# A change to a kernel

A Trainium2 kernel in raw Bass. Each change is traced through the code before it is run; then its result is given, and at the end why.

## The inputs

From the reference program:

~~~python
D_MODEL = 1024
BATCH = 1
SEQ = 256
DEPTH = 2
NSA_HEADS = 8
NSA_GROUPS = 2
NSA_HPG = NSA_HEADS // NSA_GROUPS
NSA_DK = 64
NSA_DV = 64
CMP_BLOCK = 32
CMP_STRIDE = 16
SLC_BLOCK = 64
N_SELECT = 16
WINDOW = 512
MLA_HEADS = 8
MLA_NOPE = 64
MLA_ROPE = 32
MLA_V = 64
MLA_Q_RANK = 384
MLA_KV_RANK = 256
ROPE_THETA = 10000.0
D_FF = 2816
N_MOD = 9
Q_BLOCK = 128
NORM_EPS = 1e-6
IN_SPLITS = (
    NSA_HEADS * NSA_DK,
    NSA_GROUPS * NSA_DK,
    NSA_GROUPS * NSA_DV,
    NSA_GROUPS * NSA_DK,
    NSA_GROUPS * NSA_DV,
    NSA_GROUPS * NSA_DK,
    NSA_GROUPS * NSA_DV,
    3 * NSA_HEADS,
    MLA_Q_RANK,
    MLA_KV_RANK,
    MLA_ROPE,
    2 * D_MODEL,
)
IN_TOTAL = sum(IN_SPLITS)
DEPTH_2 = 1
CONV_WIDTH = 512
CONV_K = 3
N_HEADS = 8
HEAD_DIM = 64
ATTN_WIDTH = N_HEADS * HEAD_DIM
N_GROUPS = 4
EXPERTS_PER_GROUP = 8
N_EXPERTS = N_GROUPS * EXPERTS_PER_GROUP
TOP_K_IN_GROUP = 2
D_EXPERT = 256
EPS = 1e-6
_drawn_inputs = setup_inputs
def setup_inputs(seed=0):
    out = dict(first_inputs(seed))
    for name, value in second_inputs(seed + 1).items():
        if name != "x":
            out[name + "_2"] = value
    return out
def setup_inputs(seed=0):
    import zlib
    import numpy as np
    out = dict(_drawn_inputs(seed))
    spreads = {}
    factors = {'cmpk_pe': 4.185,
     'mla_q_norm': 8.0,
     'mla_kv_norm': 8.0,
     'norm1_w_2': 5.949,
     'b_forget_2': 35.576,
     'q_norm_w_2': 56.18,
     'k_norm_w_2': 54.486,
     'norm2_w_2': 26.826,
     'b_router_group_2': 39.31,
     'b_router_expert_2': 52.04}
    for name, (base, spread) in spreads.items():
        noise = np.random.default_rng([zlib.crc32(name.encode()), seed]).standard_normal(out[name].shape)
        drawn = base * np.exp(spread * noise) if base else spread * noise
        out[name] = __import__('jax').numpy.asarray(drawn.astype(out[name].dtype))
    for name, factor in factors.items():
        out[name] = (out[name] * factor).astype(out[name].dtype)
    return out
~~~

## The kernel

This version passes the check below. Parts that the changes do not touch are left out, as marked.

~~~python
import numpy as np
from contextlib import ExitStack
import concourse.bass as bass
from concourse import mybir
F32 = mybir.dt.float32
F32R = mybir.dt.float32r
BF16 = mybir.dt.bfloat16
ALU = mybir.AluOpType
ACT = mybir.ActivationFunctionType
AX = mybir.AxisListType
P = 128
S = 256
T = S // P
D = 1024
KD = D // P
DEPTH = 2
# ... lines 17 to 19 left out
F_UNIT = 256
D_FF = 2816
FFN_UNITS = D_FF // F_UNIT
# ... lines 23 to 31 left out
BLK = 2048
UNIT = 3 * BLK
MIX_IN_UNITS, MERGE_UNITS = 6, 3
LAYER_UNITS = 2 * FFN_UNITS + MIX_IN_UNITS + MERGE_UNITS
HYB_IN_UNITS = 7
HYB_U0 = DEPTH * LAYER_UNITS
MOE_U0 = HYB_U0 + HYB_IN_UNITS + MERGE_UNITS
# ... lines 39 to 44 stand in the diff
C_CQ, C_CKV, C_KR, C_GN, C_KC, C_KS, C_KW, C_Q, C_V = 0, 384, 640, 672, 696, 952, 1080, 1208, 1720
PROJ = C_V
MIX_COLS = 1976
U2_COLS = MIX_COLS - 2 * 768
UQ_OFF = 3520
HYB_QKV = 1536
# ... lines 51 to 58 stand in the diff
SLOPES = [2.0 ** (-8.0 * (h + 1) / HEADS) for h in range(HEADS)]
CHAIN_PER_LAYER = 64
def program(nc, stream, experts, ada, consts, vecs, layer_vecs, cmp_w1, fnorm, x_in, out):
    ctx = ExitStack()
    with ctx:
# ... lines 64 to 71 left out
        uT_hi = sb("uT_hi", [P, KD, S], F32R)
        uT_lo = sb("uT_lo", [P, KD, S], F32R)
        gate_bc = sb("gate_bc", [P, D])
        ada_w = sb("ada_w", [P, 2, KD, ADA_COLS])
        ada_sum = sb("ada_sum", [P, ADA_COLS])
        cst = sb("cst", [P, K_ALL])
        vec = sb("vec", [P, V_ALL])
# ... lines 79 to 110 left out
        ss, ms, sq, rstd = stat[:, 0:2], stat[:, 2:4], stat[:, 4:6], stat[:, 6:8]
# ... lines 112 to 118 left out
        xn, uTf, diag = at(0, T, D), at(2048, KD, S), at(4096, KD, P)
        first_w = [ada_w[:, 0], ada_w[:, 1]] + [at(5120 + i * KD * ADA_COLS, KD, ADA_COLS) for i in range(3)]
        act_g, hid = at(6144, T, F_UNIT), at(6656, T, F_UNIT)
# ... lines 122 to 148 left out
        fn_bc = at(8192, D)
# ... lines 150 to 177 left out
        usf = [at(2048 + i * D, KD, P) for i in range(EXPERT_GROUPS)]
        us_hi = [rat(1024, KD, P), uT_hi[:, :, 0:P], uT_hi[:, :, P:S], rat(1024, KD, P)]
        us_lo = [rat(2048, KD, P), uT_lo[:, :, 0:P], uT_lo[:, :, P:S], rat(2048, KD, P)]
# ... lines 181 to 185 left out
        ACC, GU, HT, MOD = bank[0:4], bank[4:6], bank[6], bank[7]
# ... lines 187 to 198 left out
        x_ready, ss_done, ms_done, sq_done = sem("x_ready"), sem("ss_done"), sem("ms_done"), sem("sq_done")
        rstd_done, xn_done = sem("rstd_done"), sem("xn_done")
# ... lines 201 to 203 left out
        gu0_done, silu_done, h_done = sem("gu0_done"), sem("silu_done"), sem("h_done")
# ... lines 205 to 247 left out
        def gate_place(i, k):
            at_ = 3 * UNIT + BLK + (i * KD + k) * 512
# ... lines 250 to 252 left out
        def expert_place(half, odd, j, order):
# ... lines 254 to 257 left out
            return raw[:, (r - 3) * BLK:(r - 2) * BLK], landed[r - 3], (MOE_U0 + turn_) * 16 + 16
# ... lines 259 to 264 left out
        def _(sp):
            sp.dma_start(cst[:, :], consts).then_inc(cst_landed, 16)
            sp.dma_start(vec[:, :], vecs).then_inc(cst_landed, 16)
            for st in range(ADA_STEPS):
# ... lines 269 to 274 left out
                if st >= ADA_STEPS - 3:
                    j = st - (ADA_STEPS - 3)
                    sp.dma_start(raw[:, j * BLK:(j + 1) * BLK], stream[j]).then_inc(landed[j], 16)
            def load_stream(first, end):
                with sp.Fori(first, end) as i:
                    for r in range(3):
                        sp.wait_ge(split_done, i * 3 + r - 2)
                        sp.dma_start(raw[:, r * BLK:(r + 1) * BLK], stream[i * 3 + r]).then_inc(landed[r], 16)
            def load(half, odd, i, j, at_, order=LAST_BEHIND, again=True):
# ... lines 284 to 291 left out
            def load_rest(half, n, at_):
                with sp.Fori(0, n // 2 - 1) as i:
# ... lines 294 to 303 left out
            sp.wait_ge(mod_step, STAGES * ADA_STEPS + 1)
# ... lines 305 to 311 left out
            with sp.If(sp.value_load(further[0:1, 1:2], min_val=0, max_val=1) > 0):
                load_first(EXPERTS // 2, first_block, True)
                load_rest(EXPERTS // 2, PER_GROUP, first_block)
                sp.wait_ge(x_ready, 2 * (3 * DEPTH + 5))
            sp.wait_ge(x_ready, 2 * (3 * DEPTH + 4))
# ... lines 317 to 319 left out
        def _(pool):
            first_pair = ADA_STEPS // 2
            def load(n, slot):
                pool.dma_start(ada_w[:, slot], ada[n]).then_inc(ada_landed[slot], 16)
            def step(pair, slot, c0, ahead):
# ... lines 325 to 328 left out
                nc.gpsimd.tensor_tensor(w, w, c_act[:, c0:c0 + 8].unsqueeze(2).to_broadcast([P, KD, ADA_COLS]),
# ... lines 330 to 340 left out
            pool.wait_ge(mod_step, ADA_STEPS + 1)
            load(ADA_STEPS, 0)
            load(ADA_STEPS + 1, 1)
            pool.wait_ge(c_ready, 1)
            c2_pair, end_pair = DEPTH * 3 * ADA_STEPS // 2, STAGES * ADA_STEPS // 2
            with pool.Fori(first_pair, c2_pair) as pair:
                for slot in range(2):
                    step(pair, slot, 0, True)
            with pool.Fori(c2_pair, end_pair - 1) as pair:
# ... lines 350 to 354 left out
        def _(act):
            def split(u, js, order=IN_LINE):
                for j in js:
                    r = (order[j] + 3) % 3
                    act.wait_ge(landed[r], (u + (order[j] - r) // 3) * 16 + 16)
                    act.wait_ge(used[j], u + 1)
                    act.activation(w_hi[:, j * BLK:(j + 1) * BLK], raw[:, r * BLK:(r + 1) * BLK], ACT.Copy).then_inc(hi_done, 1)
            def expert_split(half, odd, js, order=LAST_BEHIND):
                for j in js:
# ... lines 364 to 366 left out
                    act.activation(w_hi[:, j * BLK:(j + 1) * BLK], place, ACT.Copy).then_inc(hi_done, 1)
            def rms_squares(q, late=None):
                for t in range(T):
                    act.wait_ge(x_ready, 2 * q + t + 1)
                    act.activation(xn[:, t], x[:, t], ACT.Square, accum_out=ss[:, t:t + 1]).then_inc(ss_done, 1)
                    act.wait_ge(ms_done, 2 * q + t + 1)
                    act.activation(sq[:, t:t + 1], ms[:, t:t + 1], ACT.Sqrt).then_inc(sq_done, 1)
                    if late is not None:
                        split(late, (t,))
            def norm(q, n, late=None):
                rms_squares(q, late)
                act.wait_ge(mod_ready, n + 1)
                for b in range(4):
                    if b % 2 == 0:
                        act.wait_ge(uT_psum, 4 * n + b + 2)
                        for k in (2 * b + 2, 2 * b + 3):
                            e = act.activation(uTf[:, k], ACC[b + 1][:, (k % 2) * S:(k % 2) * S + S], ACT.Identity,
                                               scale=modf[:, 8 + k:9 + k], bias=modf[:, k:k + 1])
                        e.then_inc(uTf_done_a, 1)
                        act.wait_ge(uTf_done_v, 2 * n + b // 2 + 1)
                    else:
                        act.wait_ge(uTf_done_a, 2 * n + b // 2 + 1)
                    act.activation(uT_hi[:, 2 * b:2 * b + 2], uTf[:, 2 * b:2 * b + 2], ACT.Copy).then_inc(uT_hi_done, 1)
                for h, g in enumerate((HT, GU[1])):
                    act.wait_ge(gate_psum, 2 * n + h + 1)
                    act.activation(gate_bc[:, h * 512:(h + 1) * 512], g[:, :], ACT.Copy).then_inc(gate_ready, 1)
            def silu(u, f):
                act.wait_ge(gu0_done, f + 1)
                act.activation(act_g[:, 0], GU[0][:, 0:F_UNIT], ACT.Silu).then_inc(silu_done, 1)
                act.wait_ge(used[1], u + 2)
                act.activation(act_g[:, 1], GU[1][:, 0:F_UNIT], ACT.Silu).then_inc(silu_done, 1)
            def h_split(f):
                act.wait_ge(hT_psum, f + 1)
                act.activation(hT_hi[:, :, :], HT[:, :].rearrange("p (f s) -> p f s", f=2), ACT.Copy).then_inc(hT_hi_done, 1)
            def ffn(u0, f0, n):
                split(u0 + 1, (0,), LAST_BEHIND)
# ... lines 403 to 415 stand in the diff
                split(u0 + 2, (0,))
                for b in range(4):
                    act.wait_ge(yT_psum, 4 * m + b + 1)
# ... lines 419 to 440 left out
            act.activation(c_act[:, :], vec[:, V_C:V_C + 16], ACT.Silu).then_inc(c_ready, 1)
            for j in range(2):
                act.wait_ge(landed[j], 16)
                act.activation(w_hi[:, j * BLK:(j + 1) * BLK], raw[:, j * BLK:(j + 1) * BLK], ACT.Copy).then_inc(hi_done, 1)
            with act.Fori(0, DEPTH) as l:
                u_mix = l * LAYER_UNITS + FFN_UNITS
                act.wait_ge(x_ready, l * 6 + 2)
                act.dma_start(lvec[:, :], layer_vecs[l]).then_inc(lvec_landed, 16)
                act.dma_start(cmpw[:, :, 0:CMP_STRIDE * DH], cmp_w1[l]).then_inc(lvec_landed, 16)
                norm(l * 3, l * 3)
                ffn(l * LAYER_UNITS, l * 2 * FFN_UNITS, FFN_UNITS)
                norm(l * 3 + 1, l * 3 + 1)
                split(u_mix, (2,))
# ... lines 454 to 517 left out
                    act.wait_ge(oT_psum, l * 4 + b + 1)
                    act.activation(oT_hi[b // 2][:, 2 * (b % 2):2 * (b % 2) + 2], bank[3 + b][:, :].rearrange("p (c s) -> p c s", c=2),
                                   ACT.Copy).then_inc(oT_hi_done, 1)
                merge(u_mix + MIX_IN_UNITS, l)
                norm(l * 3 + 2, l * 3 + 2, late=u_mix + MIX_IN_UNITS + MERGE_UNITS)
                ffn(l * LAYER_UNITS + FFN_UNITS + MIX_IN_UNITS + MERGE_UNITS, l * 2 * FFN_UNITS + FFN_UNITS, FFN_UNITS)
            q6, n6 = 3 * DEPTH, 3 * DEPTH
            act.wait_ge(x_ready, 2 * q6 + 2)
            act.dma_start(fn_bc, fnorm).then_inc(fn_landed, 16)
            rms_squares(q6)
            norm(q6 + 1, n6)
            u = HYB_U0
            split(u, (2,))
            for m in range(HYB_IN_UNITS):
                if m + 1 < HYB_IN_UNITS:
# ... lines 533 to 567 left out
            for b in range(2):
                act.wait_ge(kh_psum, b + 1)
                act.activation(kT_h[:, 2 * b:2 * b + 2], bank[2 + 2 * b][:, :].rearrange("p (c s) -> p c s", c=2), ACT.Copy,
                               scale=vec[:, V_KN:V_KN + 1]).then_inc(kh_ready, 1)
# ... lines 572 to 579 left out
            norm(q6 + 2, n6 + 1)
# ... lines 581 to 595 left out
            def picks_out(n, tiles):
# ... lines 597 to 602 left out
                act.activation(sparse_w[:, 0:tiles], GU[1][:, 64:64 + tiles * PER_GROUP].rearrange("p (i e) -> p i e", i=tiles),
# ... lines 604 to 607 left out
            def sparse_unit(half, odd, first=False, last=False):
                if not first:
                    sparse_h_split(half * 2 + (MOE_F0 + odd - 1))
                if not last:
                    expert_split(*after(half, odd), (0,))
                act.wait_ge(used[1], half * 2 + (MOE_U0 + odd + 2))
                act.activation(act_g[:, 0], GU[0][:, 0:F_UNIT], ACT.Silu).then_inc(silu_done, 2)
                if not last:
                    expert_split(*after(half, odd), (1,))
                expert_split(half, odd, (2,), IN_LINE if last else LAST_BEHIND)
# ... lines 618 to 622 left out
            def expert_group(n, beside, first=False, last=False):
# ... lines 624 to 628 left out
                with act.Fori(0, halves - 1) as i:
                    sparse_unit(i + half, 1)
                    sparse_unit(i + (half + 1), 0)
                sparse_unit(half + halves - 1, 1, last=last)
                if last:
# ... lines 634 to 655 left out
        def _(dve):
            V = nc.vector
            links = [0, 0]
            def link(ins, layer=None):
                links[0] += 1
                ins.then_inc(chain, 1)
                dve.wait_ge(chain, links[1] + links[0])
            def split(u, js, order=IN_LINE):
                for j in js:
                    b, r = slice(j * BLK, (j + 1) * BLK), (order[j] + 3) % 3
                    dve.wait_ge(hi_done, u * 3 + order[j] + 1)
                    V.tensor_tensor(w_lo[:, b], raw[:, r * BLK:(r + 1) * BLK], f32(w_hi[:, b]), ALU.subtract).then_inc(split_done, 1)
            def expert_split(half, odd, js, order=LAST_BEHIND):
                for j in js:
                    b, place = slice(j * BLK, (j + 1) * BLK), expert_place(half, odd, j, order)[0]
                    dve.wait_ge(hi_done, (half * 2 + (MOE_U0 + odd)) * 3 + (order[j] + 1))
                    V.tensor_tensor(w_lo[:, b], place, f32(w_hi[:, b]), ALU.subtract).then_inc(split_done, 1)
            def rms(q, t):
                c = slice(t, t + 1)
                dve.wait_ge(ss_done, 2 * q + t + 1)
                V.tensor_scalar(ms[:, c], ss[:, c], 1.0 / D, EPS, ALU.mult, ALU.add).then_inc(ms_done, 1)
                dve.wait_ge(sq_done, 2 * q + t + 1)
                V.reciprocal(rstd[:, c], sq[:, c]).then_inc(rstd_done, 1)
                dve.wait_ge(rstd_done, 2 * q + t + 1)
            def modulation(n, gain=None, half=1.0):
                dve.wait_ge(mod_step, n * ADA_STEPS + ADA_STEPS + 1)
                link(V.tensor_tensor(modf[:, :], MOD[:, 0:24], vec[:, bass.ds(V_BADA + n * 24, 24)], ALU.add))
                e = V.tensor_scalar(modf[:, 8:16], modf[:, 8:16], 1.0, None, ALU.add)
                if gain is not None:
                    link(e)
                    e = V.tensor_tensor(modf[:, 8:16], modf[:, 8:16], gain, ALU.mult)
                e.then_inc(mod_ready, 1)
                for k in range(KD):
                    d = V.tensor_scalar(diag[:, k], ident, modf[:, 16 + k:17 + k], half, ALU.mult, ALU.mult)
                d.then_inc(diag_done, 1)
                dve.wait_ge(mod_ready, n + 1)
            def norm_tile(q, t):
                rms(q, t)
                V.tensor_scalar(xn[:, t], x[:, t], rstd[:, t:t + 1], None, ALU.mult).then_inc(xn_done, 1)
            def norm(q, n, tiles=range(T), late=None):
                for t in tiles:
                    norm_tile(q, t)
                for b in (0, 2):
                    dve.wait_ge(uT_psum, 4 * n + b + 1)
                    for k in (2 * b, 2 * b + 1):
                        e = V.tensor_scalar(uTf[:, k], ACC[b][:, (k % 2) * S:(k % 2) * S + S], modf[:, 8 + k:9 + k], modf[:, k:k + 1],
                                            ALU.mult, ALU.add)
                    e.then_inc(uTf_done_v, 1)
                for b in range(4):
                    dve.wait_ge(uT_hi_done, 4 * n + b + 1)
                    V.tensor_tensor(uT_lo[:, 2 * b:2 * b + 2], uTf[:, 2 * b:2 * b + 2], f32(uT_hi[:, 2 * b:2 * b + 2]),
# ... lines 707 to 721 stand in the diff
                                ALU.subtract).then_inc(hT_ready, 1)
            def x_update(n, done, banks=ACC, between=lambda: None):
                for t in range(T):
                    if t == 0:
                        dve.wait_ge(first_tile, n + 1)
                    else:
                        between()
                        dve.wait_ge(*done)
                    for h in range(2):
                        m = V.tensor_tensor(upd[:, t, h], banks[2 * t + h][:, :], gate_bc[:, h * 512:(h + 1) * 512], ALU.mult)
# ... lines 732 to 750 stand in the diff
                for t in range(T):
                    dve.wait_ge(pa_psum, 2 * m + t + 1)
                    for h in range(2):
                        e = V.tensor_tensor(y[:, t, h * 512:(h + 1) * 512], gates[h][:, t], ACC[2 * t + h][:, :], ALU.mult)
# ... lines 755 to 769 left out
                following()
                split(u0 + 2, (2,))
                def rest():
                    between()
                    if more:
                        split(u0 + 3, (0,))
                x_update(stage, (used[1], u0 + 4), between=rest)
# ... lines 777 to 835 left out
            for j in range(2):
                b = slice(j * BLK, (j + 1) * BLK)
                dve.wait_ge(hi_done, j + 1)
                V.tensor_tensor(w_lo[:, b], raw[:, b], f32(w_hi[:, b]), ALU.subtract).then_inc(split_done, 1)
# ... lines 840 to 850 stand in the diff
                split(u_mix, (2,))
                split(u_mix + 1, (0, 1))
                dve.wait_ge(w_done, l * 7 + 1)
# ... lines 854 to 966 left out
                    V.tensor_tensor(oT_lo[b // 2][:, 2 * (b % 2):2 * (b % 2) + 2], bank[3 + b][:, :].rearrange("p (c s) -> p c s", c=2),
                                    f32(oT_hi[b // 2][:, 2 * (b % 2):2 * (b % 2) + 2]), ALU.subtract).then_inc(oT_ready, 1)
                dve.wait_ge(w_evac_a, l * 9 + 9)
# ... lines 970 to 986 stand in the diff
            split(u, (2,))
            for m in range(HYB_IN_UNITS):
                if m + 1 < HYB_IN_UNITS:
# ... lines 990 to 1006 left out
            V.tensor_scalar(qk_gain[:, 0:1], vec[:, V_QN:V_QN + 1], DH ** -0.5, None, ALU.mult)
            V.tensor_scalar(qk_ss, qk_ss, 1.0 / DH, EPS, ALU.mult, ALU.add).then_inc(qkn_ms, 1)
            dve.wait_ge(w_evac_a, DEPTH * 9 + 9)
            bf = vec[:, V_BF:V_BF + 8].unsqueeze(1).to_broadcast([P, T, 8])
# ... lines 1011 to 1031 left out
            for j in range(3):
                for c in range(4):
                    w = vec[:, V_CONV + 3 * c + j:V_CONV + 3 * c + j + 1]
# ... lines 1035 to 1057 left out
            merge(um, DEPTH, n6, gate_sets_h, lambda: modulation(n6 + 1, gain=vec[:, V_N2:V_N2 + 8]),
                  lambda: norm_tile(q6 + 2, 0), more=False)
            norm(q6 + 2, n6 + 1, (1,))
            def gathered(n, i):
                dve.wait_ge(us_psum, 2 * n + 2)
                for k in range(4, KD):
# ... lines 1064 to 1073 left out
            br = vec[:, V_BR:V_BR + 36].unsqueeze(1).to_broadcast([P, T, 36])
# ... lines 1075 to 1098 left out
            V.tensor_copy(g_total, GU[1][:, 0:4])
            link(V.tensor_tensor(g_cum[:, :, :], GU[1][:, 4:12].rearrange("p (t g) -> p t g", t=T), g_sel[:, :, :], ALU.mult))
# ... lines 1101 to 1128 left out
            def sparse_unit(half, odd, i, e, first=False, last=False):
                if not first:
                    sparse_h_split(half * 2 + (MOE_F0 + odd - 1))
                if not last:
                    expert_split(*after(half, odd), (0,))
                dve.wait_ge(silu_done, (half * 2 + (MOE_F0 + odd)) * 2 + 2)
                V.scalar_tensor_tensor(hid[:, 0], act_g[:, 0], sparse_w[:, i, bass.ds(e, 1)], GU[0][:, F_UNIT:2 * F_UNIT],
                                       ALU.mult, ALU.mult).then_inc(h_done, 2)
                if not last:
                    expert_split(*after(half, odd), (1,))
                expert_split(half, odd, (2,), IN_LINE if last else LAST_BEHIND)
            def expert_group(n, i, beside, first=False, last=False):
# ... lines 1141 to 1143 left out
                with dve.Fori(0, halves - 1) as e:
                    sparse_unit(e + half, 1, i, e * 2 + 1)
                    sparse_unit(e + (half + 1), 0, i, e * 2 + 2)
                sparse_unit(half + halves - 1, 1, i, PER_GROUP - 1, last=last)
                if last:
# ... lines 1149 to 1160 left out
            x_update(n6 + 1, (spread_done, 1), SPREAD)
            with dve.If(dve.value_load(further[0:1, 1:2], min_val=0, max_val=1) > 0):
# ... lines 1163 to 1172 left out
                x_update(n6 + 2, (spread_done, 2), SPREAD)
        @block.tensor
        def _(pe):
# ... lines 1176 to 1179 left out
            def need(u, seen, off, n, order=IN_LINE):
                for j in range(off // BLK, (off + n - 1) // BLK + 1):
                    if j not in seen:
                        pe.wait_ge(split_done, u * 3 + order[j] + 1)
                        seen.add(j)
            def mm3(dst, xh, xl, off, n, first, last):
                pe.matmul(dst, xh, w_hi[:, off:off + n], start=first, stop=False, skip_group_check=True)
                pe.matmul(dst, xh, w_lo[:, off:off + n], start=False, stop=False, skip_group_check=True)
                return pe.matmul(dst, xl, w_hi[:, off:off + n], start=False, stop=last, skip_group_check=True)
            def tok(t):
                return slice(t * P, (t + 1) * P)
            def ada_step(n, col, first=None):
                if first is not None:
                    pe.wait_ge(mod_ready, first)
                pe.wait_ge(ada_ready, n - ADA_STEPS + 1)
                for h in range(2):
                    m = pe.matmul(MOD[:, bass.ds(col + h, 1)], ada_sum[:, h * P:(h + 1) * P], ones[:, 0:1],
                                  start=True, stop=True, skip_group_check=True)
                m.then_inc(mod_step, 1)
            def columns(u, ncol, b0, ada_n=None, ada_c=0, stage=None, off0=0, close=(0, 1, 2), first_of=None):
                seen, n2 = set(), ncol - 512
                m = None
                for k in range(KD):
                    off = off0 + k * ncol
                    need(u, seen, off, ncol)
                    if first_of is not None and k % 2 == 0:
                        pe.wait_ge(uT_ready, 4 * first_of + k // 2 + 1)
                    for t in range(T):
                        m = mm3(bank[b0 + t][:, 0:min(512, ncol)], uT_hi[:, k, tok(t)], uT_lo[:, k, tok(t)], off, min(512, ncol),
                                k == 0, k == KD - 1)
                        if n2 > 0:
                            dst = bank[b0 + 2][:, t * n2:(t + 1) * n2]
                            m = mm3(dst, uT_hi[:, k, tok(t)], uT_lo[:, k, tok(t)], off + 512, n2, k == 0 and t == 0, k == KD - 1)
                    for j in close:
                        if k < KD - 1 and off < (j + 1) * BLK <= off + ncol:
                            m.then_inc(used[j], 1)
                    if ada_n is not None and k == 3:
                        ada_step(ada_n, ada_c, stage)
                m.then_inc(w_done, 1)
                for j in close:
                    if (j + 1) * BLK > off0 + (KD - 1) * ncol:
                        release(used[j])
                if ada_n is not None:
                    ada_step(ada_n + 1, ada_c + 2)
# ... lines 1224 to 1230 stand in the diff
                        if t == T - 1:
                            m.then_inc(uT_psum, 1)
# ... lines 1233 to 1242 stand in the diff
                    if first_of is not None and t == 1 and k == 0:
                        pe.wait_ge(gate_ready, 2 * first_of + 2)
                    m = mm3(GU[t][:, :], uT_hi[:, k, tok(t)], uT_lo[:, k, tok(t)], k * 512, 512, k == 0, k == KD - 1)
                    if k == KD - 1 and t == 0:
                        m.then_inc(gu0_done, 1)
                    if t == T - 1 and k in (3, 7):
                        m.then_inc(used[k // 4], 1)
            def turn(f):
                pe.wait_ge(h_done, f * 2 + 2)
                for t in range(T):
                    for c in range(2):
                        m = pe.transpose(HT[:, c * S + t * P:c * S + (t + 1) * P], hid[:, t, c * P:(c + 1) * P], ident)
# ... lines 1255 to 1261 stand in the diff
                                False, last and c == 1)
                    if last and (t, c) == (0, 1):
# ... lines 1264 to 1281 stand in the diff
                seen = {}
                for t in range(T):
                    pe.wait_ge(*ready[t])
                    for k, (u, off) in enumerate(chunks):
                        need(u, seen.setdefault(str(u), set()), off, D)
# ... lines 1287 to 1291 left out
            def merge(u0, m, close2):
# ... lines 1293 to 1305 left out
                for half in range(2):
                    for t in range(T):
                        for k in range(4 * half, 4 * half + 4):
                            u, off = (u1, BLK + k * D) if k < 4 else (u2, (k - 4) * D)
                            need(u, seen.setdefault(str(u), set()), off, D)
# ... lines 1311 to 1314 left out
                            for h in range(2):
                                e = mm3(ACC[2 * t + h][:, :], yT_hi[:, k, tok(t)], yT_lo[:, k, tok(t)], off + h * 512, 512, k == 0, k == KD - 1)
                            if (t, k) == (0, KD - 1):
                                e.then_inc(first_tile, 1)
                            elif t == T - 1 and k % 2 == 1:
                                e.then_inc(used[off // BLK], 1)
# ... lines 1321 to 1343 left out
            def pv_job(j0, jobs, j, v_copied):
                kind, qt, g = jobs[j]
                pe.wait_ge(pt_copied_a, j0 + j + 1)
                if v_copied is not None:
# ... lines 1348 to 1381 left out
            def turn_rows(dst, src, cols, parts=P):
                for t in range(T):
                    m = pe.transpose(dst[0:parts, t * P:(t + 1) * P], src(t, cols), ident)
# ... lines 1385 to 1390 left out
            for st in range(ADA_STEPS):
                slot = st % len(first_w)
                pe.wait_ge(first_landed[slot], 16 * (st // len(first_w)) + 16)
                for h in range(2):
                    for k in range(KD):
                        m = pe.matmul(MOD[:, 2 * st + h:2 * st + h + 1], first_w[slot][:, k, h * P:(h + 1) * P], c_act[:, k:k + 1],
                                      start=k == 0, stop=k == KD - 1, skip_group_check=True)
                m.then_inc(mod_step, 1)
            with pe.Fori(0, DEPTH) as l:
                u_mix = l * LAYER_UNITS + FFN_UNITS
                norm(l * 3, l * 3)
                ffn(l * LAYER_UNITS, l * 2 * FFN_UNITS, FFN_UNITS, l * 3, l * 3 + 1)
                norm(l * 3 + 1, l * 3 + 1)
                stage = l * 3 + 2
                for m in range(2):
                    if m == 1:
                        pe.wait_ge(gate_ready, l * 6 + 4)
                    columns(u_mix + m, 768, 3 * m, stage * ADA_STEPS + 2 * m, 4 * m, stage if m == 0 else None,
                            first_of=l * 3 + 1 if m == 0 else None)
                pe.wait_ge(w_evac_a, l * 9 + 2)
                pe.wait_ge(w_evac_v, l * 3 + 1)
                columns(u_mix + 2, U2_COLS, 0, stage * ADA_STEPS + 4, 8, close=(0,))
                src = lambda t, cols: proj[:, t, cols]
# ... lines 1414 to 1474 left out
                seen = set()
                for b in range(4):
                    for k in range(3):
                        off = UQ_OFF + k * 768 + (b % 2) * 384
                        need(u_mix + 2, seen, off, 384)
# ... lines 1480 to 1487 left out
                need(u_mix + 3, set(), 0, BLK)
# ... lines 1489 to 1524 left out
                seen = {m: set() for m in (3, 4, 5)}
                def beside(j):
# ... lines 1527 to 1530 left out
                    for i, k in GATE_CHUNKS[j]:
                        m, off = gate_place(i, k)
                        need(u_mix + m, seen[m], off, 512)
                        for t in range(T):
                            e = mm3(bank[2 + t][:, :], uT_hi[:, k, tok(t)], uT_lo[:, k, tok(t)], off, 512, k == 0, k == KD - 1)
                        if k % 4 == 3:
                            e.then_inc(used[off // BLK], 1)
                        if k == KD - 1:
                            release(w_done)
                    if j % 2 == 1:
                        ada_step(stage * ADA_STEPS + 6 + j // 2, 12 + j - 1)
# ... lines 1542 to 1551 left out
                norm(l * 3 + 2, l * 3 + 2)
                ffn(l * LAYER_UNITS + FFN_UNITS + MIX_IN_UNITS + MERGE_UNITS, l * 2 * FFN_UNITS + FFN_UNITS, FFN_UNITS, l * 3 + 2, l * 3 + 3)
            n6, u = 3 * DEPTH, HYB_U0
            norm(n6, n6 + 1)
            evac_a = [2, 4, 6, 8, 9, 10, 11]
            for m in range(HYB_IN_UNITS):
                if m == 1:
                    pe.wait_ge(gate_ready, 2 * n6 + 2)
# ... lines 1560 to 1562 left out
                columns(u + m, 768 if m < 6 else 520, 3 * (m % 2), (n6 + 1) * ADA_STEPS + 2 * m if m < 6 else None, 4 * m,
                        n6 + 1 if m == 0 else None, first_of=n6 if m == 0 else None)
# ... lines 1565 to 1603 left out
            norm(n6 + 1, n6 + 2)
            pe.wait_ge(uT_ready, 4 * n6 + 8)
            pe.wait_ge(gate_ready, 2 * n6 + 4)
            need(um + 2, set(), 2 * BLK, BLK)
            for t in range(T):
                for k in range(KD):
                    m = mm3(HT[:, 64 * t:64 * t + 36], uT_hi[:, k, tok(t)], uT_lo[:, k, tok(t)], 2 * BLK + 36 * k, 36, k == 0, k == KD - 1)
# ... lines 1611 to 1613 left out
            pe.matmul(GU[1][:, 0:4], ones, g_sel[:, 0], start=True, stop=False, skip_group_check=True)
            pe.matmul(GU[1][:, 0:4], ones, g_sel[:, 1], start=False, stop=True, skip_group_check=True)
            pe.matmul(GU[1][:, 4:8], tri[:, 0:P], g_sel[:, 0], start=True, stop=True, skip_group_check=True)
            pe.matmul(GU[1][:, 8:12], ones, g_sel[:, 0], start=True, stop=False, skip_group_check=True)
            pe.matmul(GU[1][:, 8:12], tri[:, 0:P], g_sel[:, 1], start=False, stop=True, skip_group_check=True).then_inc(count_psum, 1)
            def gather(i):
                for k in range(KD):
                    for t in range(T):
                        m = pe.matmul(bank[GATHER_BANKS[i][k // 4]][:, (k % 4) * P:(k % 4 + 1) * P], xn[:, t, k * P:(k + 1) * P], pick[:, t, i],
# ... lines 1623 to 1630 left out
            def gather_weights(tiles):
                for i in range(tiles):
                    for t in range(T):
                        m = pe.matmul(GU[1][:, 64 + i * PER_GROUP:64 + (i + 1) * PER_GROUP], pick[:, t, i], e_w[:, t],
                                      start=t == 0, stop=t == T - 1, skip_group_check=True)
                m.then_inc(sw_psum, 1)
            def sparse_gate_up(u, n, i, first=False):
                seen = set()
                for k in range(KD):
                    need(u, seen, k * 512, 512, IN_LINE if first else LAST_BEHIND)
                    if k % 4 == 0:
                        pe.wait_ge(us_ready, 2 * n + k // 4 + 1)
                    m = mm3(GU[0][:, :], us_hi[i][:, k], us_lo[i][:, k], k * 512, 512, k == 0, k == KD - 1)
                    if k in (3, 7):
                        m.then_inc(used[k // 4], 1)
            def sparse_turn(f):
                pe.wait_ge(h_done, f * 2 + 2)
                for c in range(2):
                    m = pe.transpose(HT[:, c * P:(c + 1) * P], hid[:, 0, c * P:(c + 1) * P], ident)
                m.then_inc(hT_psum, 1)
            def sparse_down(u, f, order=LAST_BEHIND, done=False, clear=False):
                pe.wait_ge(hT_ready, f + 1)
                need(u, set(), 2 * BLK, BLK, order)
                for c in range(2):
                    for h in range(2):
                        m = mm3(ACC[h][:, :], hTs_hi[:, c], hTs_lo[:, c], 2 * BLK + c * D + h * 512, 512, False, done and c == 1)
# ... lines 1657 to 1662 left out
            def spread(n, i, first, last):
                pe.wait_ge(ys_ready, n + 1)
                for t in range(T):
                    for h in range(2):
                        m = pe.matmul(SPREAD[2 * t + h][:, :], pick_T[:, i, tok(t)], y_s[n][:, h * 512:(h + 1) * 512],
                                      start=first, stop=last, skip_group_check=True)
                    if last:
                        m.then_inc(first_tile if t == 0 else spread_done, 1)
            def expert_group(n, i, beside, first=False, last=False):
# ... lines 1672 to 1684 left out
                with pe.Fori(2, PER_GROUP) as e:
# ... lines 1686 to 1688 left out
                if last:
# ... lines 1690 to 1715 left out
            with pe.If(pe.value_load(further[0:1, 1:2], min_val=0, max_val=1) > 0):
                pe.wait_ge(x_ready, 2 * (3 * DEPTH + 4))
# ... lines 1718 to 1742 left out
    half = ROPE // 2
# ... lines 1744 to 1754 left out
def kernel(**inputs):
# ... lines 1756 to 1769 left out
    def put_ffn(gate, up, down):
        gu = np.concatenate([rows(gate), rows(up)], axis=2)
        put(gu, rows(down))
    def put_merge(wa, wb, wo, tail=None):
# ... lines 1774 to 1776 left out
        put(ro[:, 4:8], *([] if tail is None else [rows(tail)]))
    splits = np.cumsum([512, 128, 128, 128, 128, 128, 128, 24, 384, 256, 32])
    for l in range(DEPTH):
        for f in range(FFN_UNITS):
            s_ = slice(f * F_UNIT, (f + 1) * F_UNIT)
# ... lines 1782 to 1789 left out
        put(rows(a["mla_w_uk"][l]), rows(a["mla_w_uv"][l]), sets[:, :2 * BLK])
        put(sets[:, 2 * BLK:5 * BLK])
        put(sets[:, 5 * BLK:])
        put_merge(a["w_branch_a"][l], a["w_branch_b"][l], a["w_out"][l])
        for f in range(FFN_UNITS):
            s_ = slice(f * F_UNIT, (f + 1) * F_UNIT)
            put_ffn(a["ffn2_gate"][l][:, s_], a["ffn2_up"][l][:, s_], a["ffn2_down"][l][s_])
    xi, cb, cc, q, k, v, fl, ga, gb = np.split(a["w_in_2"][0], np.cumsum([512] * 6 + [8, D]), axis=1)
# ... lines 1798 to 1803 left out
        put_ffn(a["w_gate_2"][0, e], a["w_up_2"][0, e], a["w_down_2"][0, e])
    assert at[0] == MOE_U0 + EXPERTS
    places = np.array([[3 * u + j for j in range(3)] for u in range(MOE_U0)])
    ffn_starts = [(l * LAYER_UNITS + o, FFN_UNITS) for l in range(DEPTH) for o in (0, LAYER_UNITS - FFN_UNITS)]
# ... lines 1808 to 1815 stand in the diff
    w_ada = np.concatenate([a["w_ada"].reshape(DEPTH, D, 3, 3 * D).transpose(0, 2, 1, 3).reshape(-1, D, 3 * D),
                            a["w_ada_2"][0].reshape(D, 2, 3 * D).transpose(1, 0, 2)], axis=0)
    ada = np.ascontiguousarray(w_ada.reshape(STAGES, P, KD, ADA_STEPS, ADA_COLS).transpose(0, 3, 1, 2, 4)
                               .reshape(STAGES * ADA_STEPS, P, KD, ADA_COLS))
    def cols(v):
        return v.reshape(-1, P).T
    vecs = np.zeros((P, V_ALL), np.float32)
# ... lines 1823 to 1829 stand in the diff
    vecs[:, V_KN] = np.tile(a["k_norm_w_2"][0], 2)
    vecs[:, V_BF:V_BF + 8] = a["b_forget_2"][0][None, :]
    vecs[:, V_BR:V_BR + 36] = np.concatenate([a["b_router_group_2"][0], a["b_router_expert_2"][0]])[None, :]
    layer_vecs = np.zeros((DEPTH, P, L_ALL), np.float32)
    cmp_w1 = np.zeros((DEPTH, P, 2, CMP_STRIDE * DH), np.float32)
    for l in range(DEPTH):
# ... lines 1836 to 1841 left out
        layer_vecs[l, :, L_QN:L_QN + 3] = cols(a["mla_q_norm"][l])
        layer_vecs[l, :, L_KVN:L_KVN + 2] = cols(a["mla_kv_norm"][l])
    arrays = {
        "weight_stream": stream, "expert_blocks": experts, "ada_steps": ada, "shape_constants": shape_constants(), "vectors": vecs,
# ... lines 1846 to 1855 left out
~~~

## The check

Each version is built for the chip and then run in the instruction-level simulator with its race detector on. The run must end, and the outputs must be finite and agree with the reference within bounds. A version can fail by a data race, a semaphore race, a deadlock, NaN or inf, wrong values, a read of memory that it has not written, or a refusal by the build. The simulator fills memory that was never written with NaN and refuses most reads of bytes that still belong to an earlier tile.

## Change 1, to the kernel above

~~~diff
--- before.py
+++ after.py
@@ -39,6 +39,7 @@
 MOE_F0 = DEPTH * 2 * FFN_UNITS
 TILE_GROUPS = EXPERT_GROUPS + 1
 IN_LINE, LAST_BEHIND = (0, 1, 2), (-1, 0, 4)
+LAST_UNIT = (-1, 0, 3)
 ADA_COLS = 256
 ADA_STEPS = 3 * D // ADA_COLS
 STAGES = 3 * DEPTH + 2
@@ -51,8 +52,8 @@
 K_ID, K_ONE, K_DIST, K_MASK, K_CMPB, K_COS, K_SIN, K_VALID, K_TRI, K_TIE8, K_TIE4, K_PLACE, K_BASE = np.cumsum(
     [0, 128, 128, 384, 384, 256, 64, 64, 2, 256, 64, 16, 128]).tolist()
 K_ALL = K_BASE + EXPERT_GROUPS
-V_C, V_BADA, V_N1, V_N2, V_CONV, V_QN, V_KN, V_BF, V_BR = np.cumsum(
-    [0, 16, STAGES * 24, 8, 8, 12, 1, 1, 8]).tolist()
+V_C, V_BADA, V_GAIN, V_HALF, V_N2, V_CONV, V_QN, V_KN, V_BF, V_BR = np.cumsum(
+    [0, 16, STAGES * 24, 8 * DEPTH, DEPTH, 8, 12, 1, 1, 8]).tolist()
 V_ALL = V_BR + 36
 L_PE, L_W2, L_QN, L_KVN = 0, 32, 160, 163
 L_ALL = 165
@@ -403,13 +404,18 @@
                 silu(u0, f0)
                 split(u0 + 1, (1,), LAST_BEHIND)
                 split(u0, (2,), LAST_BEHIND)
-                with act.Fori(1, n) as i:
+                with act.Fori(1, n - 1) as i:
                     h_split(f0 + i - 1)
                     split(u0 + i + 1, (0,), LAST_BEHIND)
                     silu(u0 + i, f0 + i)
                     split(u0 + i + 1, (1,), LAST_BEHIND)
                     split(u0 + i, (2,), LAST_BEHIND)
+                h_split(f0 + n - 2)
+                split(u0 + n, (0,), LAST_BEHIND)
+                split(u0 + n - 1, (2,), LAST_UNIT)
+                silu(u0 + n - 1, f0 + n - 1)
                 h_split(f0 + n - 1)
+                split(u0 + n, (1,))
             def merge(u0, m):
                 split(u0, (2,))
                 split(u0 + 1, (0, 1, 2))
@@ -707,15 +713,10 @@
                                     ALU.subtract).then_inc(uT_ready, 1)
                 if late is not None:
                     split(late, (1,))
-            def hidden(f, weight):
+            def hidden(f):
                 for t in range(T):
                     dve.wait_ge(silu_done, f * 2 + t + 1)
-                    up = GU[t][:, F_UNIT:2 * F_UNIT]
-                    if weight is None:
-                        h = V.tensor_tensor(hid[:, t], act_g[:, t], up, ALU.mult)
-                    else:
-                        h = V.scalar_tensor_tensor(hid[:, t], act_g[:, t], dense_w[:, t, bass.ds(weight, 1)], up, ALU.mult, ALU.mult)
-                    h.then_inc(h_done, 1)
+                    V.tensor_tensor(hid[:, t], act_g[:, t], GU[t][:, F_UNIT:2 * F_UNIT], ALU.mult).then_inc(h_done, 1)
             def h_split(f):
                 dve.wait_ge(hT_hi_done, f + 1)
                 V.tensor_tensor(hT_lo[:, :, :], HT[:, :].rearrange("p (f s) -> p f s", f=2), f32(hT_hi[:, :, :]),
@@ -732,19 +733,24 @@
                     link(m)
                     xt = x[:, t].rearrange("p (h c) -> p h c", h=2)
                     V.tensor_tensor(xt, xt, upd[:, t], ALU.add).then_inc(x_ready, 1)
-            def ffn(u0, f0, n, stage, following, between=lambda: None, moe=False):
+            def ffn(u0, f0, n, stage, following, between):
                 split(u0 + 1, (0,), LAST_BEHIND)
-                hidden(f0, 0 if moe else None)
+                hidden(f0)
                 split(u0 + 1, (1,), LAST_BEHIND)
                 split(u0, (2,), LAST_BEHIND)
-                with dve.Fori(1, n) as i:
+                with dve.Fori(1, n - 1) as i:
                     h_split(f0 + i - 1)
                     split(u0 + i + 1, (0,), LAST_BEHIND)
-                    hidden(f0 + i, i if moe else None)
+                    hidden(f0 + i)
                     split(u0 + i + 1, (1,), LAST_BEHIND)
                     split(u0 + i, (2,), LAST_BEHIND)
+                h_split(f0 + n - 2)
+                split(u0 + n, (0,), LAST_BEHIND)
+                following()
+                split(u0 + n - 1, (2,), LAST_UNIT)
+                hidden(f0 + n - 1)
                 h_split(f0 + n - 1)
-                following()
+                split(u0 + n, (1,))
                 x_update(stage, (used[2], u0 + n + 1), between=between)
             def merge(u0, m, stage, gates, following, between, more=True):
                 split(u0, (2,))
@@ -840,11 +846,13 @@
             dve.wait_ge(x_landed, 16)
             dve.wait_ge(cst_landed, 32)
             V.memset(stat[:, 0:2], 0.0).then_inc(x_ready, 2)
+            modulation(0, half=0.5)
+            norm_tile(0, 0)
+            links_before = links[0]
             with dve.Fori(0, DEPTH) as l:
-                links[:] = [0, l * CHAIN_PER_LAYER]
+                links[:] = [0, l * CHAIN_PER_LAYER + links_before]
                 u_mix = l * LAYER_UNITS + FFN_UNITS
-                modulation(l * 3, half=0.5)
-                norm(l * 3, l * 3)
+                norm(l * 3, l * 3, (1,))
                 ffn(l * LAYER_UNITS, l * 2 * FFN_UNITS, FFN_UNITS, l * 3, lambda: modulation(l * 3 + 1),
                     lambda: norm_tile(l * 3 + 1, 0))
                 norm(l * 3 + 1, l * 3 + 1, (1,))
@@ -970,17 +978,19 @@
                 merge(u_mix + MIX_IN_UNITS, l, l * 3 + 1, gates_m, lambda: modulation(l * 3 + 2, half=0.5), lambda: norm_tile(l * 3 + 2, 0))
                 norm(l * 3 + 2, l * 3 + 2, (1,), late=u_mix + MIX_IN_UNITS + MERGE_UNITS)
                 ffn(l * LAYER_UNITS + FFN_UNITS + MIX_IN_UNITS + MERGE_UNITS, l * 2 * FFN_UNITS + FFN_UNITS, FFN_UNITS,
-                    l * 3 + 2, lambda: None)
+                    l * 3 + 2, lambda: modulation(l * 3 + 3, gain=vec[:, bass.ds(V_GAIN + l * 8, 8)], half=vec[:, bass.ds(V_HALF + l, 1)]),
+                    lambda: norm_tile(l * 3 + 3, 0))
                 assert links[0] <= CHAIN_PER_LAYER
                 if links[0] < CHAIN_PER_LAYER:
                     V.memset(pad, 0.0).then_inc(chain, CHAIN_PER_LAYER - links[0])
-            links[:] = [0, DEPTH * CHAIN_PER_LAYER]
+            links[:] = [0, DEPTH * CHAIN_PER_LAYER + links_before]
             q6, n6 = 3 * DEPTH, 3 * DEPTH
-            modulation(n6, gain=vec[:, V_N1:V_N1 + 8])
             dve.wait_ge(fn_landed, 16)
             for t in range(T):
-                rms(q6, t)
-                V.scalar_tensor_tensor(x[:, t], x[:, t], rstd[:, t:t + 1], fn_bc, ALU.mult, ALU.mult).then_inc(x_ready, 1)
+                if t > 0:
+                    norm_tile(q6, t)
+                dve.wait_ge(xn_done, 2 * q6 + t + 1)
+                V.tensor_tensor(x[:, t], xn[:, t], fn_bc, ALU.mult).then_inc(x_ready, 1)
             dve.wait_ge(x_ready, 2 * (q6 + 2))
             norm(q6 + 1, n6)
             u = HYB_U0
@@ -1224,7 +1234,7 @@
             def norm(n, q):
                 pe.wait_ge(x_ready, 2 * q + 2)
                 for t in range(T):
-                    pe.wait_ge(xn_done, 2 * n + t + 1)
+                    pe.wait_ge(xn_done, 2 * q + t + 1)
                     for b in range(4):
                         for k in (2 * b, 2 * b + 1):
                             m = pe.transpose(ACC[b][:, (k % 2) * S + t * P:(k % 2) * S + (t + 1) * P], xn[:, t, k * P:(k + 1) * P], ident)
@@ -1233,10 +1243,12 @@
                 pe.wait_ge(diag_done, n + 1)
                 for h, b in enumerate((HT, GU[1])):
                     pe.matmul(b[:, :], ones, diag[:, 4 * h:4 * h + 4], start=True, stop=True).then_inc(gate_psum, 1)
-            def gate_up(u, first_of=None):
+            def gate_up(u, first_of=None, middle=None):
                 seen = set()
                 order = [(k, t) for k in range(KD) for t in range(T)] if first_of is None else [(k, t) for t in range(T) for k in range(KD)]
                 for k, t in order:
+                    if middle is not None and (k, t) == (KD // 2, 0):
+                        middle()
                     need(u, seen, k * 512, 512, LAST_BEHIND if first_of is None else IN_LINE)
                     if first_of is not None and t == 0 and k % 2 == 0:
                         pe.wait_ge(uT_ready, 4 * first_of + k // 2 + 1)
@@ -1255,7 +1267,7 @@
                 m.then_inc(hT_psum, 1)
             def down(u, f, last=False):
                 pe.wait_ge(hT_ready, f + 1)
-                need(u, set(), 2 * BLK, BLK, LAST_BEHIND)
+                need(u, set(), 2 * BLK, BLK, LAST_UNIT if last else LAST_BEHIND)
                 for t, c in [(t, c) for t in range(T) for c in range(2)]:
                     for h in range(2):
                         m = mm3(ACC[2 * t + h][:, :], hT_hi[:, c, tok(t)], hT_lo[:, c, tok(t)], 2 * BLK + c * D + h * 512, 512,
@@ -1264,18 +1276,21 @@
                         m.then_inc(first_tile, 1)
                 m.then_inc(used[2], 1)
             def ffn(u0, f0, n, nn, stage):
+                ada_step(stage * ADA_STEPS, 0, stage)
                 gate_up(u0, nn)
-                if stage is not None:
-                    ada_step(stage * ADA_STEPS, 0, stage)
-                    ada_step(stage * ADA_STEPS + 1, 2)
+                ada_step(stage * ADA_STEPS + 1, 2)
                 for b in range(4):
                     pe.matmul(ACC[b][:, :], zeros[:, 0:P], zeros[:, :], start=True, stop=False, skip_group_check=True)
-                with pe.Fori(1, n) as i:
+                with pe.Fori(1, n - 1) as i:
                     turn(f0 + i - 1)
                     gate_up(u0 + i)
-                    if stage is not None:
-                        ada_step(stage * ADA_STEPS + i + 1, i * 2 + 2)
+                    ada_step(stage * ADA_STEPS + i + 1, i * 2 + 2)
                     down(u0 + i - 1, f0 + i - 1)
+                def finish():
+                    ada_step(stage * ADA_STEPS + n, 2 * n)
+                    down(u0 + n - 2, f0 + n - 2)
+                turn(f0 + n - 2)
+                gate_up(u0 + n - 1, middle=finish)
                 turn(f0 + n - 1)
                 down(u0 + n - 1, f0 + n - 1, last=True)
             def half_product(lhs, chunks, closes, ready, done):
@@ -1808,8 +1823,8 @@
     for u0, n in ffn_starts:
         for u in range(u0, u0 + n + 1):
             for j in range(3):
-                if (u, j) not in ((u0, 0), (u0, 1), (u0 + n, 2)):
-                    places[u, j] = 3 * u + LAST_BEHIND[j]
+                if (u, j) not in ((u0, 0), (u0, 1), (u0 + n, 1), (u0 + n, 2)):
+                    places[u, j] = 3 * u + (LAST_UNIT if u == u0 + n - 1 else LAST_BEHIND)[j]
     blocks = units.reshape(-1, P, 3, BLK).transpose(0, 2, 1, 3).reshape(-1, P, BLK)
     stream, experts = np.empty((MOE_U0 * 3, P, BLK), np.float32), np.ascontiguousarray(blocks[MOE_U0 * 3:])
     stream[places.reshape(-1)] = blocks[:MOE_U0 * 3]
@@ -1823,7 +1838,8 @@
     vecs[:, V_C:V_C + 8] = a["c"][0].reshape(P, KD)
     vecs[:, V_C + 8:V_C + 16] = a["c_2"][0].reshape(P, KD)
     vecs[:, V_BADA:V_BADA + STAGES * 24] = cols(np.concatenate([a["b_ada"].reshape(-1), a["b_ada_2"].reshape(-1)]))
-    vecs[:, V_N1:V_N1 + 8] = cols(a["norm1_w_2"][0])
+    vecs[:, V_GAIN:V_HALF - 8], vecs[:, V_HALF - 8:V_HALF] = 1, cols(a["norm1_w_2"][0])
+    vecs[:, V_HALF:V_HALF + DEPTH - 1], vecs[:, V_HALF + DEPTH - 1] = 0.5, 1
     vecs[:, V_N2:V_N2 + 8] = cols(a["norm2_w_2"][0])
     vecs[:, V_CONV:V_CONV + 12] = a["conv_w_2"][0].reshape(3, 4, P).transpose(2, 1, 0).reshape(P, 12)
     vecs[:, V_QN] = np.tile(a["q_norm_w_2"][0], 2)
~~~

### Trace

1. The hunks in order.
- Adds `LAST_UNIT = (-1, 0, 3)`.
- `V_N1` is replaced by `V_GAIN` (16 columns) and `V_HALF` (2 columns).
- ACT `ffn`: the last trip is peeled; splits go to `w_hi`, and `split(u0 + n, (1,))` is added.
- DVE `hidden` loses its weight argument.
- DVE `ffn`: same peel; `following()` moves before the last `hidden`.
- DVE main: `modulation(0)` and `norm_tile(0, 0)` move before the loop, and `chain` gets the offset `links_before`.
- Second ffn of a layer: it gets `modulation(l * 3 + 3, ...)` and `norm_tile(l * 3 + 3, 0)` as `between`. The q6 norm now goes through `xn`.
- PE `norm` waits on `xn_done` by q; `gate_up` gets `middle`; `down` takes `LAST_UNIT`; PE `ffn` moves `ada_step`s into MOD.
- Host: `places` and `vecs` follow.

2. Stream order, with U = u0+n-1. `places` gives (U,0) 3U-1, (U,1) 3U, (U-1,2) 3(U-1)+4 = 3U+1, (U+1,0) 3U+2, (U,2) 3U+3, (U+1,1) 3U+4, (U+1,2) 3U+5. No position repeats. ACT issues the loop's last trip (3U-1, 3U, 3U+1), then `split(u0 + n, (0,))` at 3U+2, `LAST_UNIT` at 3U+3, and the new (1,) at 3U+4. DVE follows the same order. For order 3, r is 0 and the `landed[0]` wait is (U+1)*16+16, which matches position 3U+3. At a layer boundary LU = U+1, position 3LU is (U,2) and 3LU+1 is (LU,1), while (LU,2) is 3LU+4. The stream is a permutation.

3. Is the peeled PE unit free of a cycle? `turn(f0+n-2)` needs the previous hidden. `gate_up(U)` raises `used[0]` at (3,1), and `middle` runs at (4,0). Its `down(U-1)` needs `hT_ready` f0+n-1, which comes from the first tail line on ACT and DVE, and `split_done` 3U+2, already given by the loop. It raises `used[2]`, letting ACT's `split(U, (2,))` pass. DVE's `following()` needs the last `ada_step`, issued before that `down`. Nothing here waits on the later half of `gate_up(U)`. The half-finished sums sit in GU; the `down` writes ACC and the ada step MOD. No conflict appears.

4. Ada steps: 0 before `gate_up`, 1 after, loop i = 1..9 gives steps 2..10 at columns 4..20, and finish gives 11 at column 22. That makes 12 = ADA_STEPS. The first waits `mod_ready` >= stage. Stage 1 is met by `modulation(0)`, and stage 3 by `modulation(2)`.

5. Vectors: ten names, ten offsets. `V_GAIN:V_HALF - 8` holds 8 ones and the next 8 columns hold norm1; `V_HALF` holds 0.5, then 1. Layer 0 ends with gain 1 and half 0.5 for stage 3, layer 1 with norm1 and 1 for stage 6. Both pointer scalars of the diag instruction are fp32 [P,1], sharing a dtype as the Trainium skill's VectorE page requires.

6. Chain: `modulation(0)` without gain makes one link, so `links_before` is 1 and layers start at 1 and 65. Each layer gains one link net. The full count against 64 lies in left-out lines and is not decided here. The early `diag` write (4096..5120) does not touch `act_g` (6144) or `hid` (6656..7168).

7. `xn_done`: DVE now makes two increments for q6, so q6+1 ends at 2*(q6+1)+2. PE's wait by q agrees: `norm(n6, n6 + 1)` waits 15 and 16 with q6 = 6.

8. Who serves the new `norm_tile(l * 3 + 3, 0)` inside `x_update`? The first meeting is l = 0, stage 2. `x_ready` starts at 2 from `V.memset(stat[:, 0:2], 0.0).then_inc(x_ready, 2)`. Each `x_update` adds one per tile, so stages 0 and 1 bring it to 6, agreeing with `rms_squares`, which waits `2 * q + t + 1`. Stage 2, t = 0 brings 7. At t = 1, DVE runs `between()` before `dve.wait_ge(*done)` and before the second tile's add. `between` is `norm_tile(3, 0)`, whose `rms(3, 0)` issues `dve.wait_ge(ss_done, 7)`.

9. Where does ss_done 7 come from? Calls of `rms_squares` for q = 0, 1, 2 give 6. The seventh is the t = 0 Square of `norm(3, 3)` at l = 1 on ACT. After its layer-0 ffn, ACT enters l = 1 and executes `act.wait_ge(x_ready, l * 6 + 2)`, that is `x_ready` >= 8, before the two DMAs and before `norm(l * 3, l * 3)`. The diff does not touch that line.

10. Can `x_ready` reach 8? The eighth increment is the tile 1 add of stage 2 on DVE, queued after `between()`. DVE holds at `ss_done` >= 7 with `x_ready` = 7, and ACT holds at `x_ready` >= 8 with `ss_done` = 6. Each needs the other's next instruction. ACT's in-order stream gives no way around the wait. Another source of `x_ready` in a left-out line would break the 7 and 8 that `rms_squares(3)` expects of tiles 0 and 1.

11. Does the first ffn of a layer share this? There ACT goes from `ffn` straight to `norm(l * 3 + 1, ...)`, whose t = 0 wait is only 2q+1, so `norm_tile(1, 0)` is served. For `norm_tile(0, 0)` before the loop, ACT's wait is 2, met by the memset. Thus layer 0 reaches its end.

12. The end of layer 1 has the same shape: ACT's `act.wait_ge(x_ready, 2 * q6 + 2)` wants 14 before `rms_squares(q6)`, while DVE at x_ready = 13 wants `ss_done` 13.

13. Weighing: stream order, PSUM use, ada count, vectors and `xn_done` hold. The link count is open. The cross wait in steps 8 to 10 does not depend on timing and is met at the end of layer 0. The forecast is a hang: DVE on `ss_done` 7, ACT on `x_ready` 8, with PE behind them waiting for `x_ready`.

Verdict before the run: it deadlocks (chance of passing: 3 in 100).

### Result

The version deadlocked.

~~~text
DeadlockException: Deadlock detected!
simulate(): machine quiescent with 9 timeline(s) still parked — deadlock:
  Core 0: DVE waits for ACT, ACT waits for DVE.
  The program has branches, so an instruction said to be still to come may never run.
  Core 0: DVE is stuck at I-3277 (TensorScalarPtr, kernel.py:682): ss_done (Sem129) is 6 and must be >= 7. ACT I-651 (Activation, kernel.py:372) adds 1 on each pass of its loop, and ACT is stuck in that loop at I-9096; 11 more instructions would add to it.
  Core 0: ACT is stuck at I-9096 (FusedRegOps, just before kernel.py:454): x_ready (Sem128) is 7 and must be >= 8. DVE I-2362 (TensorTensor, kernel.py:735) adds 1 on each pass of its loop, and DVE is stuck in that loop at I-3277; 13 more instructions would add to it.
  Core 0: SP is stuck at I-9050 (FusedRegOps, just before kernel.py:283): blocks_split (Sem104) is 95 and must be >= 96. DVE I-2223 (TensorTensor, kernel.py:673) adds 1 on each pass of its loop, and DVE is stuck in that loop at I-3277; 132 more instructions would add to it.
  Core 0: PL is stuck at I-512 (TensorTensor, kernel.py:338): mod_step (Sem126) is 49 and must be >= 50. PE I-4507 (Matmult, kernel.py:1206) adds 1 on each pass of its loop, and PE is stuck in that loop at I-4476; 31 more instructions would add to it.
  Cor
~~~

## Trying a fix

Steps 8 to 10 found it: the message's DVE `ss_done` 6 against 7 and ACT `x_ready` 7 against 8 are that pair. The repair here lets ACT square tile 0 before both full-tile waits (step 12's too), so DVE must normalise q6's tile 1 before waiting for `fn_landed`.

~~~diff
--- before.py
+++ after.py
@@ -451,8 +451,8 @@
             with act.Fori(0, DEPTH) as l:
                 u_mix = l * LAYER_UNITS + FFN_UNITS
+                norm(l * 3, l * 3)
                 act.wait_ge(x_ready, l * 6 + 2)
                 act.dma_start(lvec[:, :], layer_vecs[l]).then_inc(lvec_landed, 16)
                 act.dma_start(cmpw[:, :, 0:CMP_STRIDE * DH], cmp_w1[l]).then_inc(lvec_landed, 16)
-                norm(l * 3, l * 3)
                 ffn(l * LAYER_UNITS, l * 2 * FFN_UNITS, FFN_UNITS)
                 norm(l * 3 + 1, l * 3 + 1)
@@ -529,7 +529,7 @@
                 ffn(l * LAYER_UNITS + FFN_UNITS + MIX_IN_UNITS + MERGE_UNITS, l * 2 * FFN_UNITS + FFN_UNITS, FFN_UNITS)
             q6, n6 = 3 * DEPTH, 3 * DEPTH
+            rms_squares(q6)
             act.wait_ge(x_ready, 2 * q6 + 2)
             act.dma_start(fn_bc, fnorm).then_inc(fn_landed, 16)
-            rms_squares(q6)
             norm(q6 + 1, n6)
             u = HYB_U0
@@ -986,8 +986,7 @@
             links[:] = [0, DEPTH * CHAIN_PER_LAYER + links_before]
             q6, n6 = 3 * DEPTH, 3 * DEPTH
+            norm_tile(q6, 1)
             dve.wait_ge(fn_landed, 16)
             for t in range(T):
-                if t > 0:
-                    norm_tile(q6, t)
                 dve.wait_ge(xn_done, 2 * q6 + t + 1)
                 V.tensor_tensor(x[:, t], xn[:, t], fn_bc, ALU.mult).then_inc(x_ready, 1)
~~~

ACT now reaches the tile 0 Square on `x_ready` 7 and 13, so DVE can finish both updates. At q6 DVE supplies `ms_done` 14 before it waits for the DMA, which closes no new cycle. All three DMAs still follow both tiles' adds, so their buffers stay protected. The remaining risk is a fault hidden behind the hang, above all in layer 1 or in buffers placed on left-out lines; it seems moderate. Chance of passing: 83 in 100.

The patched version passed the check.

The pass confirms that both cycles, layer 0's and step 12's, are gone; the patched version was not run on a chip. The patch cures the fault and keeps the early `norm_tile`. It gives up the overlap of the layer DMAs with `norm` and of the `fnorm` DMA with `rms_squares(q6)`. "DVE must normalise q6's tile 1" first holds only because this patch puts that DMA behind all of `rms_squares(q6)`. No run tested the hunks alone.

## Why change 1 failed

The deciding rule comes from the code, confirmed by the message: two in-order streams each hold, behind a wait, the increment that the other needs. Before the change this ffn had the default empty `between`, so both tile adds preceded the next norm and ACT's wait for both was met. A chip would hang too; the cycle does not depend on timing (not run).

The trace in hindsight. The forecast was right, by the real cause, and steps 8 to 10 decided it. Step 12's second cycle was not reached in the failing run; the patched version mends that place too. One phrase in step 10 is false: "Each needs the other's next instruction". Behind ACT's wait stand two `dma_start`s and the wait of `rms_squares` before the Square, and behind DVE's wait stand the rest of `norm_tile`, the `used[2]` wait, the multiplies and a link before the add. Step 1's "moves `ada_step`s into MOD" is also wrong: `ada_step` already wrote MOD, and the diff only changes where PE `ffn` calls it. Step 6 left the link count open on left-out lines; the pass of the patched version, which has the same count, settles it. Step 13's PE at an `x_ready` wait is likely, since the message is cut off before PE.

To carry over. When the next stage's norm of tile 0 is moved between the two tile updates, check every wait on the partner engine ahead of its tile 0 work: one that still asks for both tiles closes a cycle, even if it only guards a DMA.
